# A change to a kernel

A Trainium2 kernel in raw Bass. Each change is traced through the code before it is run; then its result is given, and at the end why.

## The inputs

From the reference program:

~~~python
D_MODEL = 2048
BATCH = 1
SEQ = 512
DEPTH = 1
DEC_BATCH = 8
DEC_SEQ = 1
PAST_LEN = 256
PAGE_SIZE = 128
HEAD_DIM = 64
N_HEADS = 16
D_ATTN = N_HEADS * HEAD_DIM
D_CONV = D_MODEL - D_ATTN
CONV_W = 3
DIL_STEPS = 128
DILATIONS = (1, 4, 16)
WINDOWS = tuple(DIL_STEPS * d for d in DILATIONS)
W_MAX = max(WINDOWS)
N_BUCKETS = 32
MAX_EXACT = N_BUCKETS // 2
MAX_DIST = W_MAX
D_FF = ((8 * D_MODEL + 2) // 3 + 255) // 256 * 256
D_PLE = 256
EPS = 1e-6
SPLITS = [D_ATTN, 2 * D_ATTN, 3 * D_ATTN, 3 * D_ATTN + D_CONV, 3 * D_ATTN + 2 * D_CONV]
D_IN = 3 * D_ATTN + 3 * D_CONV
kernel_name = "hymba_dilated_swa_shortconv_step"
_drawn_inputs = setup_inputs
def setup_inputs(seed: int = 0) -> dict:
    key = jax.random.key(seed)
    ks = jax.random.split(key, 24)
    f32 = jnp.float32
    nrm = lambda k, shape, s=1.0: jax.random.normal(k, shape, f32) * s
    gain = lambda k, shape: 1.0 + 0.05 * jax.random.normal(k, shape, f32)
    L_buf = min(W_MAX, PAST_LEN)
    return {
        "x_prompt": nrm(ks[0], (BATCH, SEQ, D_MODEL)),
        "x_sample": nrm(ks[1], (DEC_BATCH, DEC_SEQ, D_MODEL)),
        "p_prompt": nrm(ks[2], (DEPTH, BATCH, SEQ, D_PLE)),
        "p_sample": nrm(ks[3], (DEPTH, DEC_BATCH, DEC_SEQ, D_PLE)),
        "cache_k": nrm(ks[4], (DEPTH, DEC_BATCH, L_buf, N_HEADS, HEAD_DIM)),
        "cache_v": nrm(ks[5], (DEPTH, DEC_BATCH, L_buf, N_HEADS, HEAD_DIM)),
        "state_conv": nrm(ks[6], (DEPTH, DEC_BATCH, CONV_W - 1, D_CONV)),
        "rel_bias": nrm(ks[7], (N_BUCKETS, N_HEADS), 0.5),
        "g_mix": gain(ks[8], (DEPTH, D_MODEL)),
        "w_in": nrm(ks[9], (DEPTH, D_MODEL, D_IN), D_MODEL ** -0.5),
        "q_norm": gain(ks[10], (DEPTH, HEAD_DIM)),
        "k_norm": gain(ks[11], (DEPTH, HEAD_DIM)),
        "conv_w": nrm(ks[12], (DEPTH, CONV_W, D_CONV), CONV_W ** -0.5),
        "g_attn_out": gain(ks[13], (DEPTH, D_ATTN)),
        "g_conv_out": gain(ks[14], (DEPTH, D_CONV)),
        "w_out": nrm(ks[15], (DEPTH, D_ATTN + D_CONV, D_MODEL), (D_ATTN + D_CONV) ** -0.5),
        "g_ffn": gain(ks[16], (DEPTH, D_MODEL)),
        "w_gate": nrm(ks[17], (DEPTH, D_MODEL, D_FF), D_MODEL ** -0.5),
        "w_up": nrm(ks[18], (DEPTH, D_MODEL, D_FF), D_MODEL ** -0.5),
        "w_down": nrm(ks[19], (DEPTH, D_FF, D_MODEL), D_FF ** -0.5),
        "g_ple": gain(ks[20], (DEPTH, D_MODEL)),
        "w_ple_gate": nrm(ks[21], (DEPTH, D_MODEL, D_MODEL), D_MODEL ** -0.5),
        "w_ple_proj": nrm(ks[22], (DEPTH, D_PLE, D_MODEL), D_PLE ** -0.5),
    }
def setup_inputs(seed=0):
    import zlib
    import numpy as np
    out = dict(_drawn_inputs(seed))
    spreads = {}
    factors = {'g_ple': 21.502}
    for name, (base, spread) in spreads.items():
        noise = np.random.default_rng([zlib.crc32(name.encode()), seed]).standard_normal(out[name].shape)
        drawn = base * np.exp(spread * noise) if base else spread * noise
        out[name] = __import__('jax').numpy.asarray(drawn.astype(out[name].dtype))
    for name, factor in factors.items():
        out[name] = (out[name] * factor).astype(out[name].dtype)
    return out
~~~

## The kernel

This version passes the check below. Parts that the changes do not touch are left out, as marked.

~~~python
from contextlib import ExitStack
import numpy as np
import concourse.bass as bass
from concourse import mybir
F32 = mybir.dt.float32
F32R = mybir.dt.float32r
ALU = mybir.AluOpType
ACT = mybir.ActivationFunctionType
X = mybir.AxisListType.X
P = 128
D_MODEL, SEQ, DEC, PAST = 2048, 512, 8, 256
HEADS, HD = 16, 64
D_ATTN = HEADS * HD
D_CONV = D_MODEL - D_ATTN
D_FF, D_PLE = 5632, 256
BUCKETS, MAX_EXACT, MAX_DIST = 32, 16, 2048
DIL_STEPS, DILATIONS = 128, (1, 4, 16)
EPS = 1e-6
MASKED = -1e30
T = SEQ + DEC
HALF = T // 2
KT = D_MODEL // P
KA = D_ATTN // P
KC = D_CONV // P
QB = SEQ // P
KU = 8
UNIT = KU * P
RAW, HILO = 2, 4
CHUNK = 11
CHUNKS = D_FF // P // CHUNK
DOWN = (6, 5)
KCACHE = PAST // P
KP = D_PLE // P
BIAS_W = 640
ROW_W = PAST + 1
V_, K_, Q_, H_, C_, B_ = 2 * D_ATTN, D_ATTN, 0, 3 * D_ATTN, 3 * D_ATTN + 2 * D_CONV, 3 * D_ATTN + D_CONV
KINDS = (V_, K_, Q_, H_, C_, B_)
PAIR_UNITS = 2 * len(KINDS)
U_CONV = KA * PAIR_UNITS
U_ATTN = U_CONV + KT
U_FFN = U_ATTN + KT
CHUNK_UNITS = 4 * CHUNK + 2 * KT
U_PLE = U_FFN + CHUNKS * CHUNK_UNITS
PT = 4
U_GATE = U_PLE + KT // PT
T_CONV = KA * len(KINDS)
T_ATTN = T_CONV + KT
T_FFN = T_ATTN + KT
CHUNK_TILES = 2 * CHUNK + KT
T_PLE = T_FFN + CHUNKS * CHUNK_TILES
T_GATE = T_PLE + KT
ROWS = dict(mix=0, ffn=KT, ple=2 * KT, attn=3 * KT, conv=3 * KT + KA, taps=3 * KT + KA + KC)
ROWS["q"] = ROWS["taps"] + 3 * KC
ROWS["k"] = ROWS["q"] + 1
N_ROWS = ROWS["k"] + 1
SQ_X = KT
SQ_CONV = SQ_X + 2 * (KC + KA - 1)
SQ_ATTN = SQ_X + 2 * (KC + KA)
SQ_FFN = SQ_ATTN + 2 * KT
SQ_PLE = SQ_FFN + 2 * KT
N_X, N_CONV, N_ATTN, N_FFN, N_PLE = range(1, 6)
CONSTANTS = 13
PIECES = 8
XP = KT // PIECES
START_SPLITS = (2, 5, 9, 12)
# ... lines 66 to 81 left out
    def __init__(self, first, per=0, turn=0):
        assert first % HILO == 0 and per % HILO == 0
        self.first, self.per, self.turn = first, per, turn
    def count(self, u):
        return self.turn * self.per + (self.first + u + 1)
    def landed(self, u):
        return self.turn * (16 * self.per // RAW) + 16 * ((self.first + u) // RAW + 1)
def build(nc, x_prompt, x_sample, p_prompt, p_sample, cache_k, cache_v, state_conv, rel_bias, g_mix,
# ... lines 90 to 94 left out
    xt_dram = nc.dram_tensor("xt_dram", (P, KT, T), F32, kind="Internal").ap()
    bias_dram = nc.dram_tensor("bias_dram", (HEADS, BIAS_W), F32, kind="Internal").ap()
    skew_dram = nc.dram_tensor("skew_dram", (HEADS, P, SEQ), F32, kind="Internal").ap()
    row_dram = nc.dram_tensor("row_dram", (KA, DEC, 2, ROW_W), F32, kind="Internal").ap()
    ctx = ExitStack()
    def sem(name):
        return ctx.enter_context(nc.semaphore(name))
    def sb(name, shape, dt=F32, scope=None):
        return (scope or ctx).enter_context(nc.sbuf_tensor(name, shape, dt))
# ... lines 104 to 108 left out
    hid = sb("hid", [P, KT, T])
# ... lines 110 to 119 left out
    row = tmp[0:2 * DEC, 3, 0:ROW_W]
    conv, gate_t, sq, qk_rstd = (tmp[:, n, :] for n in range(4))
# ... lines 122 to 126 left out
    mix = ExitStack()
# ... lines 128 to 138 left out
    small_nat = sb("small_nat", [DEC + 2, 3, P], scope=mix)
    u_t = sb("u_t", [P, 2 + T], scope=mix)
    skew = sb("skew", [P, 2, SEQ], scope=mix)
    prob = sb("prob", [P, 2, SEQ], scope=mix)
    pthi = sb("pthi", [P, QB, 2, P], F32R, mix)
    ptlo = sb("ptlo", [P, QB, 2, P], F32R, mix)
    stats = sb("stats", [P, 4], scope=mix)
    kv = sb("kv", [P, DEC * KCACHE, P], scope=mix)
    qkv_s = sb("qkv_s", [P, 3, DEC], scope=mix)
    kq_s = sb("kq_s", [P, DEC], scope=mix)
    kq_pair = sb("kq_pair", [P, DEC, 2], scope=mix)
    key_sc = sb("key_sc", [P, KCACHE, 2 * DEC], scope=mix)
    row_bias = sb("row_bias", [2 * DEC, ROW_W], scope=mix)
    row_stats = sb("row_stats", [2 * DEC, 4], scope=mix)
    new_diag = sb("new_diag", [2 * DEC, 2 * DEC], scope=mix)
    p_cols = sb("p_cols", [P, 3, 2 * DEC], scope=mix)
    out_s = sb("out_s", [P, DEC, 2], scope=mix)
    mix.close()
    start = ExitStack()
    x_nat = sb("x_nat", [P, QB, D_MODEL], scope=start)
    xs_nat = sb("xs_nat", [DEC, D_MODEL], scope=start)
# ... lines 160 to 174 left out
    before = ExitStack()
# ... lines 176 to 183 left out
    acc = ctx.enter_context(nc.psum_tensor("acc", [P, 2, 2, 512], F32))
    aux = ctx.enter_context(nc.psum_tensor("aux", [P, 4, 512], F32))
    BANK_S, BANK_D, BANK_T, BANK_O = range(4)
    def halves(tile):
        return tile.rearrange("p (h t) -> p h t", h=2)
    def acc_of(slot):
        return acc[:, slot, :, 0:HALF]
# ... lines 191 to 194 left out
    s_unit = sem("unit_multiplied")
    s_read = sem("product_read")
    s_x = sem("operand_tile_split")
    s_xhi = sem("operand_hi_written")
    l_rows, l_xs, l_table, l_state = sem("rows_landed"), sem("xs_landed"), sem("table_landed"), sem("state_landed")
# ... lines 200 to 209 left out
    s_nat, s_natsb, s_vhi, s_v2 = sem("nat_transposed"), sem("nat_copied"), sem("v_hi"), sem("v_split")
    s_u, s_tap, s_conv = sem("u_ready"), sem("conv_tap"), sem("conv_ready")
    s_ident, s_sqs, s_zero, s_pad = (sem("identity_cleared"), sem("squares_step"), sem("squares_cleared"),
                                     sem("u_padded"))
    d_v, d_k, d_small = sem("v_stored"), sem("k_stored"), sem("small_stored")
    l_skew = sem("skew_landed")
    s_score, s_biased, s_max, s_nmax, s_exp = (sem("scores"), sem("biased"), sem("row_max"), sem("row_max_negated"),
                                               sem("exponentials"))
    s_rden, s_prob, s_pt, s_pthi, s_pt2, s_pv, s_o = (sem("row_sum_inverted"), sem("probabilities"),
                                                      sem("probs_transposed"), sem("probs_hi"), sem("probs_split"),
                                                      sem("values_weighted"), sem("attention_read"))
    l_kc, l_vc, l_row = sem("cached_k_landed"), sem("cached_v_landed"), sem("row_bias_landed")
    s_qd, s_qb, s_mul, s_key, s_str, s_row, s_sexp, s_pc, s_spv, s_out = (
        sem("q_diagonal"), sem("q_spread"), sem("keys_times_q"), sem("key_scores"), sem("samples_transposed"),
# ... lines 224 to 234 left out
    FIRST = Span(0)
# ... lines 236 to 238 left out
        def load(at, u, w, k0, nk, col, width=P):
            if not (at.first + u < RAW):
                sp.wait_ge(s_wlo, at.count(u) - RAW)
                sp.sem_inc(s_freed, 1)
            sp.dma_start(wraw[:, u % RAW, 0:nk * width].rearrange("p (k m) -> p k m", k=nk),
                         w[k0 * P:(k0 + nk) * P, bass.ds(col, width)].rearrange("(k p) m -> p k m", p=P)
                         ).then_inc(landed[u % RAW], 16)
        def pair(at, j):
            for n, kind in enumerate(KINDS):
                load(at, 2 * n, w_in, 0, KU, j * P + kind)
                load(at, 2 * n + 1, w_in, KU, KU, j * P + kind)
# ... lines 250 to 263 left out
        def chunk_of(first, row0, col0):
            with sp.Fori(0, CHUNK) as f:
                at = Span(first, 4, f)
                for n, w in enumerate((w_gate, w_up)):
                    load(at, 2 * n, w, 0, KU, f * P + col0)
                    load(at, 2 * n + 1, w, KU, KU, f * P + col0)
            with sp.Fori(0, KT // 2) as i:
                at = Span(first + 4 * CHUNK, 4, i)
                for b in range(2):
                    load(at, b, w_down, row0, DOWN[0], i * (2 * P) + b * P)
                for b in range(2):
                    load(at, 2 + b, w_down, row0 + DOWN[0], DOWN[1], i * (2 * P) + b * P)
# ... lines 276 to 285 left out
    def _(pe):
        mm = nc.tensor.matmul
        def unit(at, u, hi, lo, tiles, slot, first, last, ready=None, between=None):
# ... lines 289 to 304 left out
        def spread_sum(lhs, tile):
            for h in range(2):
                done = mm(aux[:, BANK_S + h, 0:HALF], lhs[:, :], tile[:, h * HALF:(h + 1) * HALF], start=True, stop=True)
            return done
        def products(out, hi, lo, rhi, rlo, begin, end):
            mm(out, hi, rhi, start=begin, stop=False)
            mm(out, hi, rlo, start=False, stop=False)
            return mm(out, lo, rhi, start=False, stop=end)
        def attention(a, g):
# ... lines 314 to 338 left out
            if g <= 7:
# ... lines 340 to 343 left out
                else:
                    pe.wait_ge(s_biased, 8 * a + g)
                rows = slice(e * HD, (e + 1) * HD)
                done = products(aux[:, BANK_S, 0:(qb + 1) * P],
                                qhi[rows, qb * P:(qb + 1) * P], qlo[rows, qb * P:(qb + 1) * P],
                                khi[rows, 0:(qb + 1) * P], klo[rows, 0:(qb + 1) * P], True, True)
                done.then_inc(s_score, 1)
            if g in (1, 2):
                if g == 2:
                    pe.wait_ge(s_mul, 2 * a + 1)
                pe.wait_ge(s_qd, 2 * a + g)
                mm(aux[:, BANK_D, :], ones[:, :], qdiag[:, :, :], start=True, stop=True).then_inc(s_qb, 1)
            if g == 5:
                pe.wait_ge(s_key, 4 * a + 4)
                for t in range(KCACHE):
                    nc.tensor.transpose(aux[0:2 * DEC, BANK_D, t * P:(t + 1) * P], key_sc[:, t, :], ident[:, :])
                mm(aux[0:2 * DEC, BANK_D, PAST:PAST + 1], kq_pair[:, :, :], ones[:, 0:1],
                   start=True, stop=True).then_inc(s_str, 1)
            if g == 7:
                pe.wait_ge(s_row, 6 * a + 6)
                mm(aux[:, BANK_D, KCACHE * 2 * DEC:(KCACHE + 1) * 2 * DEC], ones[0:2 * DEC, :], new_diag[:, :],
                   start=True, stop=True)
                for t in range(KCACHE):
                    done = nc.tensor.transpose(aux[:, BANK_D, t * 2 * DEC:(t + 1) * 2 * DEC],
                                               row[:, t * P:(t + 1) * P], ident[0:2 * DEC, 0:2 * DEC])
                done.then_inc(s_str, 1)
# ... lines 370 to 377 left out
        def heads(j, a, g):
            if g == 9:
                if a is not None:
                    pe.wait_ge(s_biased, 8 * a + 8)
                    pe.wait_ge(s_out, 4 * a + 4)
                pe.wait_ge(s_sq, 2 * j + 1)
                spread_sum(headsum, sq).then_inc(s_ssq, 1)
            if g == 10:
                pe.wait_ge(s_root, 2 * j + 1)
                pe.wait_ge(s_sq, 2 * j + 2)
                spread_sum(headsum, sq).then_inc(s_ssq, 1)
                if a is not None:
                    pe.wait_ge(s_pt2, 8 * a + 8)
                    pe.wait_ge(s_o, 2 * a + 2)
                pe.wait_ge(s_read, 6 * j + 3)
                nc.tensor.transpose(aux[0:DEC, BANK_O, 0:P], v_t[:, SEQ:T], ident[:, :])
                for b in range(QB):
                    done = nc.tensor.transpose(aux[:, BANK_T, b * P:(b + 1) * P], v_t[:, b * P:(b + 1) * P], ident[:, :])
                done.then_inc(s_nat, 1)
            if g == 11:
                pe.wait_ge(s_natsb, 5 * j + 2)
                pe.wait_ge(s_qk, 2 * j + 1)
                pe.wait_ge(s_u, j + 1)
                nc.tensor.transpose(aux[0:DEC, BANK_O, P:2 * P], k_t[:, SEQ:T], ident[:, :])
                nc.tensor.transpose(aux[0:DEC + 2, BANK_O, 2 * P:3 * P], u_t[:, SEQ:SEQ + 2 + DEC], ident[:, :])
                for b in range(QB):
                    done = nc.tensor.transpose(aux[:, BANK_T, b * P:(b + 1) * P], k_t[:, b * P:(b + 1) * P], ident[:, :])
                done.then_inc(s_nat, 1)
        def pair(at, j, a):
            for g in range(PAIR_UNITS):
                n = g // 2
                if a is None and g == 1:
                    small_inputs()
                if g % 2 == 0 and (a is not None or n >= 2):
                    pe.wait_ge(s_read, 6 * j + (n - 1))
                if a is None and g == 2:
                    pe.wait_ge(s_cp0, 5)
                unit(at, g, xhi, xlo, range(g % 2 * KU, (g % 2 + 1) * KU), n % 2, g % 2 == 0, g % 2 == 1,
                     (s_x, g * KU + 1) if a is None and g < 2 else None,
                     transpose_later if a is None and g == 0 else None)
                if a is None and g == 4:
                    pe.wait_ge(s_xt, KT)
                    pe.wait_ge(s_sqs, SQ_X)
                    spread_sum(ones, acc_attn).then_inc(s_nsum, 1)
                if a is not None:
                    attention(a, g)
                heads(j, a, g)
        def transpose_x(t):
            if t % XP == 0:
                pe.wait_ge(l_x[t // XP], 16)
            if t >= 4:
                pe.wait_ge(s_xt, t - 3)
            for b in range(QB):
                done = nc.tensor.transpose(aux[:, t % 4, b * P:(b + 1) * P], x_nat[:, b, t * P:(t + 1) * P], ident[:, :])
            done.then_inc(s_tr0, 1)
        def transpose_later(n):
            transpose_x(KU + n)
# ... lines 435 to 483 left out
        def transpose_p():
            pe.wait_ge(l_p, 32)
            for t in range(KP):
                for q in range(QB):
                    nc.tensor.transpose(aux[:, BANK_T + t, q * P:(q + 1) * P], p_nat[:, q, t * P:(t + 1) * P],
                                        ident[:, :])
            for t in range(KP):
                done = nc.tensor.transpose(aux[:, BANK_S, t * DEC:(t + 1) * DEC],
                                           ps_nat[:, t * P:(t + 1) * P], ident[0:DEC, 0:DEC])
            done.then_inc(s_ptr, 1)
        def f_tile(at, c, f, fresh=False):
            for n in range(2):
                pe.wait_ge(s_read, f * 2 + (T_FFN + c * CHUNK_TILES + n - 1))
                for part in range(2):
                    unit(at, 2 * n + part, xhi, xlo, range(part * KU, (part + 1) * KU), n, part == 0, part == 1,
                         (s_x, 2 * KT + 1 + part * KU) if fresh and n == 0 else None)
                    if fresh and n == 0 and part == 0:
                        transpose_p()
                    if fresh and n == 1 and part == 0:
                        pe.wait_ge(s_p2, KP)
                        pe.wait_ge(s_sqs, SQ_FFN)
                        spread_sum(ones, acc_h).then_inc(s_nsum, 1)
# ... lines 506 to 541 left out
        def transpose_y(n):
            pe.wait_ge(s_y, n * 2)
            nc.tensor.transpose(aux[0:DEC, BANK_D, 0:P], y_t[:, SEQ:T], ident[:, :])
            for b in range(QB):
                done = nc.tensor.transpose(aux[:, BANK_S, b * P:(b + 1) * P], y_t[:, b * P:(b + 1) * P], ident[:, :])
            done.then_inc(s_ytr, 1)
# ... lines 548 to 566 left out
    def _(act):
        on = nc.scalar.activation
        def split(at, u):
            act.wait_ge(landed[u % RAW], at.landed(u))
            if not (at.first + u < HILO):
                act.wait_ge(s_unit, at.count(u) - HILO)
            on(whi[:, u % HILO, :], wraw[:, u % RAW, :], ACT.Copy).then_inc(s_whi, 1)
        def root_of(tile, width):
            return on(halves(tile[:, :]), aux_sum, ACT.Sqrt, bias=EPS, scale=1.0 / width)
        def attention(a, g):
            if 1 <= g <= 8:
                c = g - 1
                w = (c % QB + 1) * P
                act.wait_ge(s_pt, 8 * a + (c + 1))
                if c >= 2:
                    act.wait_ge(s_pv, 4 * a + c // 2)
                on(pthi[:, 0:c % QB + 1, c % 2, :], aux[:, BANK_T, 0:w].rearrange("p (k f) -> p k f", f=P), ACT.Copy
                   ).then_inc(s_pthi, 1)
            if g <= 7:
                w = (g % QB + 1) * P
                act.wait_ge(s_nmax, 8 * a + (g + 1))
                on(prob[:, g % 2, 0:w], prob[:, g % 2, 0:w], ACT.Exp, bias=stats[:, 1:2],
                   accum_out=stats[:, 2:3]).then_inc(s_exp, 1)
            if g == 5:
                act.wait_ge(s_row, 6 * a + 3)
                on(row[:, :], row[:, :], ACT.Exp, bias=row_stats[:, 1:2], accum_out=row_stats[:, 2:3]
                   ).then_inc(s_sexp, 1)
        def q_hi(j):
            act.wait_ge(s_qk, 2 * j + 2)
            on(qhi[:, :], q_t[:, 0:SEQ], ACT.Copy).then_inc(s_qkhi, 1)
        def heads(j, a, g, last):
            if g == 7:
                if a is not None:
                    act.wait_ge(s_ssq, 2 * j)
                act.wait_ge(s_read, 6 * j + 3)
                on(sq[:, :], k_t[:, :], ACT.Square).then_inc(s_sq, 1)
            if g == 9:
                act.wait_ge(s_ssq, 2 * j + 1)
                if a is not None:
                    act.wait_ge(s_qk, 2 * j)
                root_of(qk_rstd, HD).then_inc(s_root, 1)
                act.wait_ge(s_read, 6 * j + 3)
                on(sq[:, :], q_t[:, :], ACT.Square).then_inc(s_sq, 1)
                act.wait_ge(s_qk, 2 * j + 1)
                if a is not None:
                    act.wait_ge(s_score, 8 * a + 8)
                on(khi[:, :], k_t[:, 0:SEQ], ACT.Copy).then_inc(s_qkhi, 1)
            if g == 10:
                act.wait_ge(s_ssq, 2 * j + 2)
                root_of(qk_rstd, HD).then_inc(s_root, 1)
                act.wait_ge(s_nat, 2 * j + 1)
                if a is not None:
                    act.wait_ge(d_v, 16 * j)
                    act.wait_ge(d_small, 64 * j)
                on(v_nat[:, :, :], aux[:, BANK_T, :].rearrange("p (b f) -> p b f", b=QB), ACT.Copy).then_inc(s_natsb, 1)
                on(small_nat[0:DEC, 0, :], aux[0:DEC, BANK_O, 0:P], ACT.Copy).then_inc(s_natsb, 1)
                if a is not None:
                    act.wait_ge(s_pv, 4 * a + 4)
                act.wait_ge(s_natsb, 5 * j + 1)
                on(vhi[:, :, :], v_nat[:, :, :], ACT.Copy).then_inc(s_vhi, 1)
                if not last:
                    q_hi(j)
            if g == 11:
                act.wait_ge(s_nat, 2 * j + 2)
                if a is not None:
                    act.wait_ge(d_k, 16 * j)
                on(k_nat[:, :, :], aux[:, BANK_T, :].rearrange("p (b f) -> p b f", b=QB), ACT.Copy).then_inc(s_natsb, 1)
                on(small_nat[0:DEC, 1, :], aux[0:DEC, BANK_O, P:2 * P], ACT.Copy).then_inc(s_natsb, 1)
                on(small_nat[0:DEC + 2, 2, :], aux[0:DEC + 2, BANK_O, 2 * P:3 * P], ACT.Copy).then_inc(s_natsb, 1)
        def pair(at, j, a, last=False):
            for g in range(PAIR_UNITS):
                split(at, g + HILO)
                if a is None and g == 4:
                    act.wait_ge(s_nsum, N_X)
                    root_of(rstd, D_MODEL).then_inc(s_nroot, 1)
                if a is not None:
                    attention(a, g)
                heads(j, a, g, last)
        def operand_hi(m, source, gain):
            return on(xhi[:, m, :], source, ACT.Copy, scale=cols[:, bass.ds(gain, 1)])
        act.dma_start(mix_rows[:, :], g_mix[0].rearrange("(t p) -> t p", p=P)).then_inc(l_mix, 16)
        for g in range(1, PIECES):
            at_g = slice(g * XP * P, (g + 1) * XP * P)
            act.dma_start(x_nat[:, :, at_g], x_prompt[0, :, at_g].rearrange("(b p) f -> p b f", p=P)
                          ).then_inc(l_x[g], 16)
            if g == 1:
                act.dma_start(xs_nat[:, :], x_sample[:, 0, :]).then_inc(l_xs, 16)
        act.wait_ge(s_tr0, 1)
        on(cols[:, 0:KT], acc[:, 1, 1, 0:KT], ACT.Copy).then_inc(s_cp0, 1)
        act.wait_ge(s_tr0, 2)
        on(hid[:, :, SEQ:T], acc[:, 1, 0, 0:KT * DEC].rearrange("p (t b) -> p t b", b=DEC), ACT.Copy).then_inc(s_cp0, 1)
        def square_x(t):
            if t >= 4:
                act.wait_ge(s_sqs, t - 3)
            act.wait_ge(s_xt, t + 1)
            on(tmp[:, t % 4, :], hid[:, t, :], ACT.Square).then_inc(s_xsq, 1)
# ... lines 663 to 673 left out
        on(cols[:, KT:N_ROWS], acc[:, 1, 1, 384:384 + N_ROWS - KT], ACT.Copy).then_inc(s_cp0, 1)
        on(state_t[:, :, :], acc[:, 1, 0, 384:512].rearrange("p (t b) -> p t b", t=KC), ACT.Copy).then_inc(s_cp0, 1)
        on(bias_sb.rearrange("h (a w) -> h a w", a=2), acc[0:HEADS, 1, :, 0:BIAS_W // 2], ACT.Copy).then_inc(s_cp0, 1)
        pair(FIRST, 0, None)
        with act.Fori(0, KA - 2) as a:
            pair(Span(PAIR_UNITS, PAIR_UNITS, a), a + 1, a)
        pair(Span((KA - 1) * PAIR_UNITS), KA - 1, KA - 2, last=True)
        at = Span(U_CONV)
        act.wait_ge(s_unit, U_CONV - 1)
        for c in range(KC):
            act.wait_ge(s_conv, c + 1)
            operand_hi(c, hid[:, KA + c, :], ROWS["conv"] + c).then_inc(s_xhi, 1)
        q_hi(KA - 1)
        for i in range(KT):
            split(at, i + HILO)
            if i == 0:
                act.wait_ge(s_nsum, N_CONV)
                on(rstd[:, 0:HALF], aux[:, BANK_D, 0:HALF], ACT.Sqrt, bias=EPS, scale=1.0 / D_CONV)
                on(rstd[:, HALF:T], aux[:, BANK_O, 0:HALF], ACT.Sqrt, bias=EPS, scale=1.0 / D_CONV).then_inc(s_nroot, 1)
            if 1 <= i <= PAIR_UNITS:
                attention(KA - 1, i - 1)
            if i < KA - 1:
                operand_hi(KC + i, hid[:, i, :], ROWS["attn"] + i).then_inc(s_xhi, 1)
            if i == 11:
                act.wait_ge(s_o, 2 * KA)
                act.wait_ge(s_out, 4 * KA)
                operand_hi(KT - 1, hid[:, KA - 1, :], ROWS["attn"] + KA - 1).then_inc(s_xhi, 1)
            if i == 14:
                act.wait_ge(s_nsum, N_ATTN)
# ... lines 703 to 756 left out
        def copy_y(n, slot):
            act.wait_ge(s_ytr, n)
            on(y_nat[:, slot, :, :], aux[:, BANK_S, :].rearrange("p (b f) -> p b f", b=QB), ACT.Copy).then_inc(s_ycp, 1)
            on(ys_nat[:, slot, :], aux[0:DEC, BANK_D, 0:P], ACT.Copy).then_inc(s_ycp, 1)
# ... lines 761 to 786 left out
    def _(dve):
        V = nc.vector
        def split(at, u):
            dve.wait_ge(s_whi, at.count(u))
            V.tensor_tensor(wlo[:, u % HILO, :], wraw[:, u % RAW, :], whi[:, u % HILO, :].bitcast(F32),
                            ALU.subtract).then_inc(s_wlo, 1)
        def scaled(out, slot, by):
            return V.tensor_tensor(halves(out), acc_of(slot), halves(by[:, :]), ALU.mult)
        def operand_lo(m, source, gain):
            return V.scalar_tensor_tensor(xlo[:, m, :], source, cols[:, bass.ds(gain, 1)],
                                          xhi[:, m, :].bitcast(F32), ALU.mult, ALU.subtract)
        def attention(a, g):
            if g == 0:
                diagonals(a, 0)
            if 1 <= g <= 8:
# ... lines 802 to 804 left out
                V.tensor_tensor(ptlo[:, 0:c % QB + 1, c % 2, :], aux[:, BANK_T, 0:w].rearrange("p (k f) -> p k f", f=P),
                                pthi[:, 0:c % QB + 1, c % 2, :].bitcast(F32), ALU.subtract).then_inc(s_pt2, 1)
            if g == 5 or g == 9:
                e = (g - 5) // 4
                dve.wait_ge(s_pv, 4 * a + 2 * (e + 1))
                V.tensor_copy(hid[e * HD:(e + 1) * HD, a, 0:SEQ], aux[e * HD:(e + 1) * HD, BANK_O, :]).then_inc(s_o, 1)
            if g <= 7:
# ... lines 812 to 815 left out
                if g >= 2:
                    dve.wait_ge(s_pt, 8 * a + (g - 1))
                dve.wait_ge(s_score, 8 * a + (g + 1))
                V.scalar_tensor_tensor(buf, aux[:, BANK_S, 0:w], HD ** -0.5, skew[:, e, SEQ - w:SEQ],
                                       ALU.mult, ALU.add).then_inc(s_biased, 1)
                dve.wait_ge(s_biased, 8 * a + (g + 1))
                V.tensor_reduce(stats[:, 0:1], buf, X, ALU.max).then_inc(s_max, 1)
                dve.wait_ge(s_max, 8 * a + (g + 1))
                V.tensor_scalar(stats[:, 1:2], stats[:, 0:1], -1.0, None, ALU.mult).then_inc(s_nmax, 1)
            if g <= 7:
                buf = prob[:, g % 2, 0:(g % QB + 1) * P]
                dve.wait_ge(s_exp, 8 * a + (g + 1))
                V.reciprocal(stats[:, 3:4], stats[:, 2:3]).then_inc(s_rden, 1)
                dve.wait_ge(s_rden, 8 * a + (g + 1))
                V.tensor_scalar(buf, buf, stats[:, 3:4], None, ALU.mult).then_inc(s_prob, 1)
            if g == 1:
                dve.wait_ge(s_qb, 2 * a + 1)
                dve.wait_ge(l_kc, 16 * a + 16)
                keys_times_q(0).then_inc(s_mul, 1)
                diagonals(a, 1)
            if g == 2:
                dve.wait_ge(s_qb, 2 * a + 2)
                keys_times_q(1).then_inc(s_mul, 1)
            if g == 3:
                dve.wait_ge(s_mul, 2 * a + 2)
                for t in range(KCACHE):
                    V.tensor_reduce(key_sc[:, t, :].rearrange("p (b e) -> p b e", b=DEC),
                                    kv.rearrange("p (b t) (e d) -> p b t e d", t=KCACHE, e=2)[:, :, t, :, :],
                                    X, ALU.add).then_inc(s_key, 1)
                V.tensor_tensor(kq_s[:, :], qkv_s[:, 0, :], qkv_s[:, 1, :], ALU.mult).then_inc(s_key, 1)
                dve.wait_ge(s_key, 4 * a + 3)
                V.tensor_tensor(kq_pair[:, :, :], kq_s[:, :].unsqueeze(2).broadcast_to([P, DEC, 2]),
                                half_mask[:, :].unsqueeze(1).broadcast_to([P, DEC, 2]), ALU.mult).then_inc(s_key, 1)
            if g == 5:
                dve.wait_ge(l_row, 16 * a + 16)
                dve.wait_ge(s_str, 2 * a + 1)
                V.scalar_tensor_tensor(row[:, :], aux[0:2 * DEC, BANK_D, 0:ROW_W], HD ** -0.5, row_bias[:, :],
                                       ALU.mult, ALU.add).then_inc(s_row, 1)
                dve.wait_ge(s_row, 6 * a + 1)
                V.tensor_reduce(row_stats[:, 0:1], row[:, :], X, ALU.max).then_inc(s_row, 1)
                dve.wait_ge(s_row, 6 * a + 2)
                V.tensor_scalar(row_stats[:, 1:2], row_stats[:, 0:1], -1.0, None, ALU.mult).then_inc(s_row, 1)
            if g == 6:
                dve.wait_ge(s_sexp, a + 1)
                V.reciprocal(row_stats[:, 3:4], row_stats[:, 2:3]).then_inc(s_row, 1)
                dve.wait_ge(s_row, 6 * a + 4)
                V.tensor_scalar(row[:, :], row[:, :], row_stats[:, 3:4], None, ALU.mult).then_inc(s_row, 1)
                dve.wait_ge(s_row, 6 * a + 5)
                V.tensor_scalar(new_diag[:, :], ident[0:2 * DEC, 0:2 * DEC], row[:, PAST:PAST + 1], None,
                                ALU.mult).then_inc(s_row, 1)
            if g == 7:
                dve.wait_ge(s_str, 2 * a + 2)
                V.tensor_copy(p_cols.rearrange("p t c -> p (t c)"), aux[:, BANK_D, 0:3 * 2 * DEC]).then_inc(s_pc, 1)
            if g == 8:
                dve.wait_ge(s_pc, a + 1)
                V.tensor_tensor(out_s[:, :, :], qkv_s[:, 2, :].unsqueeze(2).broadcast_to([P, DEC, 2]),
                                p_cols[:, KCACHE, :].rearrange("p (b e) -> p b e", b=DEC), ALU.mult).then_inc(s_out, 1)
                dve.wait_ge(s_out, 4 * a + 1)
                dve.wait_ge(s_spv, a + 1)
# ... lines 875 to 879 left out
        def diagonals(a, e):
            dve.wait_ge(s_cols, 3 * a + 3)
            V.tensor_tensor(qdiag[:, :, :], ident[:, :].unsqueeze(1).broadcast_to([P, 4, P]),
                            qkv_s[:, 0, 4 * e:4 * e + 4].unsqueeze(2).broadcast_to([P, 4, P]),
                            ALU.mult).then_inc(s_qd, 1)
        def keys_times_q(e):
            part = kv.rearrange("p (b t) f -> p b t f", t=KCACHE)[:, 4 * e:4 * e + 4, :, :]
            return V.tensor_tensor(part, part, aux[:, BANK_D, :].rearrange("p (b f) -> p b f", b=4)
                                   .unsqueeze(2).broadcast_to([P, 4, KCACHE, P]), ALU.mult)
        def norm_q(j):
            norm_head(q_t, ROWS["q"], 2 * j + 1)
            V.tensor_copy(qkv_s[:, 0, :], q_t[:, SEQ:T]).then_inc(s_cols, 1)
            V.tensor_copy(qkv_s[:, 2, :], v_t[:, SEQ:T]).then_inc(s_cols, 1)
            dve.wait_ge(s_vhi, j + 1)
            V.tensor_tensor(vlo[:, :, :], v_nat[:, :, :], vhi[:, :, :].bitcast(F32), ALU.subtract).then_inc(s_v2, 1)
            dve.wait_ge(s_qkhi, 2 * j + 2)
            V.tensor_tensor(qlo[:, :], q_t[:, 0:SEQ], qhi[:, :].bitcast(F32), ALU.subtract).then_inc(s_qk2, 1)
        def heads(j, a, g, last):
# ... lines 898 to 939 left out
                def tap(t):
                    return cols[:, bass.ds(j + (ROWS["taps"] + t * KC), 1)]
# ... lines 942 to 954 left out
            if g == 11:
# ... lines 956 to 959 left out
                if a is None:
                    dve.wait_ge(d_spill, 64)
                V.tensor_tensor(hid[:, j + KA, :], conv[:, :], gate_t[:, :], ALU.mult).then_inc(s_conv, 1)
        def norm_head(tile, gain, n):
            dve.wait_ge(s_root, n + 1)
            V.reciprocal(qk_rstd[:, :], qk_rstd[:, :]).then_inc(s_inv, 1)
            dve.wait_ge(s_inv, n + 1)
            V.scalar_tensor_tensor(tile[:, :], tile[:, :], cols[:, gain:gain + 1], qk_rstd[:, :],
                                   ALU.mult, ALU.mult).then_inc(s_qk, 1)
            dve.wait_ge(s_qk, n + 1)
        def pair(at, j, a, last=False):
            for g in range(PAIR_UNITS):
                split(at, g + HILO)
                if a is not None:
                    attention(a, g)
                heads(j, a, g, last)
        V.memset(ones[:, :], 1.0).then_inc(s_const, 1)
        V.memset(rel[BUCKETS:BUCKETS + 1, :], 1.0).then_inc(s_const, 1)
        V.memset(acc_conv, 0.0).then_inc(s_const, 1)
        V.memset(acc_attn, 0.0).then_inc(s_const, 1)
        for e in range(2):
            for d in range(2):
                V.memset(headsum[e * HD:(e + 1) * HD, d * HD:(d + 1) * HD], float(e == d)).then_inc(s_const, 1)
                V.memset(half_mask[e * HD:(e + 1) * HD, d:d + 1], float(e == d)).then_inc(s_const, 1)
        for t in range(KT):
# ... lines 985 to 987 left out
            gain = cols[:, ROWS["mix"] + t:ROWS["mix"] + t + 1]
            V.tensor_scalar(xhi[:, t, :], hid[:, t, :], gain, None, ALU.mult).then_inc(s_xhi, 1)
            dve.wait_ge(s_xhi, t + 1)
            operand_lo(t, hid[:, t, :], ROWS["mix"] + t).then_inc(s_x, 1)
            if t in START_SPLITS:
                split(FIRST, START_SPLITS.index(t))
        dve.wait_ge(s_const, CONSTANTS)
        pair(FIRST, 0, None)
        with dve.Fori(0, KA - 2) as a:
            pair(Span(PAIR_UNITS, PAIR_UNITS, a), a + 1, a)
        pair(Span((KA - 1) * PAIR_UNITS), KA - 1, KA - 2, last=True)
        at = Span(U_CONV)
        for c in range(KC):
            dve.wait_ge(s_xhi, KT + c + 1)
            operand_lo(c, hid[:, KA + c, :], ROWS["conv"] + c).then_inc(s_x, 1)
        norm_q(KA - 1)
        for i in range(KT):
            m = (KA + i) % KT
            split(at, i + HILO)
            if 1 <= i <= PAIR_UNITS:
                attention(KA - 1, i - 1)
            if i < KA - 1 or i == 11:
                t = min(i, KA - 1)
                dve.wait_ge(s_xhi, KT + KC + t + 1)
                operand_lo(KC + t, hid[:, t, :], ROWS["attn"] + t).then_inc(s_x, 1)
            if i == 0:
                dve.wait_ge(s_nroot, N_CONV)
                V.reciprocal(rstd[:, :], rstd[:, :]).then_inc(s_ninv, 1)
                dve.wait_ge(s_ninv, N_CONV)
            dve.wait_ge(s_unit, U_CONV + i + 1)
            if i > 0:
                dve.wait_ge(s_h, i)
            scaled(act_t[:, :], i % 2, rstd).then_inc(s_read, 1)
            dve.wait_ge(s_read, T_CONV + i + 1)
            dve.wait_ge(l_res[i % 2], 16 * (i // 2 + 1))
            V.tensor_tensor(hid[:, m, :], act_t[:, :], res[:, i % 2, :], ALU.add).then_inc(s_h, 1)
            if i == KT - 1:
                dve.wait_ge(s_nroot, N_ATTN)
                V.reciprocal(rstd_attn[:, :], rstd_attn[:, :]).then_inc(s_ninv, 1)
        dve.wait_ge(s_ninv, N_ATTN)
        for part in range(2):
            with dve.Fori(0, 2) as i:
                at = Span(U_ATTN + 8 * part, 4, i)
                for b in range(4):
                    m = i * 4 + (8 * part + b)
                    split(at, b + HILO)
                    dve.wait_ge(s_unit, m + (U_ATTN + 1))
                    dve.wait_ge(s_h, m + KT)
                    scaled(act_t[:, :], b % 2, rstd_attn).then_inc(s_read, 1)
                    dve.wait_ge(s_read, m + (T_ATTN + 1))
                    V.tensor_tensor(hid[:, m, :], act_t[:, :], hid[:, m, :], ALU.add).then_inc(s_h, 1)
                    if part == 0:
                        dve.wait_ge(s_xhi, m + (2 * KT + 1))
                        operand_lo(m, hid[:, m, :], m + ROWS["ffn"]).then_inc(s_x, 1)
        for m in range(KT // 2, KT):
            dve.wait_ge(s_xhi, 2 * KT + m + 1)
# ... lines 1044 to 1129 left out
    def _(pool):
        G = nc.gpsimd
        def apart():
            pool.sem_inc(s_passed, 1)
        def add_squares(total, tile, before):
            pool.wait_ge(s_sqs, before)
            G.tensor_tensor(gsq[:, :], tile, tile, ALU.mult).then_inc(s_sqs, 1)
            pool.wait_ge(s_sqs, before + 1)
            G.tensor_tensor(total, total, gsq[:, :], ALU.add).then_inc(s_sqs, 1)
        def load_keys(a):
            pool.dma_start(kv[:, :, :], cache_k[0].rearrange("b (t p) h d -> p (b t) (h d)", p=P)[
                :, :, bass.ts(a, P)]).then_inc(l_kc, 16)
        def load_bias(a):
            pool.dma_start(row_bias[:, :], row_dram[a].rearrange("b e i -> (b e) i")).then_inc(l_row, 16)
        def load_skew(a):
            pool.dma_start(skew[:, :, :], skew_dram[bass.ds(a * 2, 2)].rearrange("e p y -> p e y")).then_inc(l_skew, 16)
        def load_values(a):
            pool.wait_ge(s_key, 4 * a + 2)
            apart()
            pool.dma_start(kv[:, :, :], cache_v[0].rearrange("b (t p) h d -> p (b t) (h d)", p=P)[
                :, :, bass.ts(a, P)]).then_inc(l_vc, 16)
        def attention(a):
            load_values(a)
            pool.wait_ge(s_row, 6 * a + 1)
            apart()
            load_bias(a + 1)
            pool.wait_ge(s_spv, a + 1)
            apart()
            load_keys(a + 1)
            pool.wait_ge(s_biased, 8 * a + 8)
            apart()
            load_skew(a + 1)
            pool.wait_ge(s_o, 2 * a + 2)
            pool.wait_ge(s_out, 4 * a + 4)
            add_squares(acc_attn, hid[:, a, :], 4 * a + (SQ_X + 2))
# ... lines 1165 to 1186 left out
        def gains(name, count, source):
            first = ROWS[name] - KT
            pool.dma_start(gain_rows[first:first + count, :], source).then_inc(l_rows, 16)
# ... lines 1190 to 1211 left out
        def store_skew(first, last):
            shifted = bias_dram[first:last, P - 1:P - 1 + SEQ]
            shifted = bass.AP(tensor=shifted.tensor, offset=shifted.offset,
                              ap=[[BIAS_W, last - first], [-1, P], [1, SEQ]])
            pool.dma_start(skew_dram[first:last], shifted).then_inc(d_skew, 16)
# ... lines 1217 to 1232 left out
        for n in range(1, KA):
            pool.wait_ge(s_unit, 7 + min(n, 4))
            store_skew(2 * n, 2 * n + 2)
        pool.dma_start(conv_sample[0, :, 0, :], state_conv[0, :, 1, :]).then_inc(d_state, 16)
        store_rows(0)
        pool.wait_ge(s_conv, 1)
        add_squares(acc_conv, hid[:, KA, :], SQ_X)
        pool.wait_ge(d_skew, 16 * KA)
        with pool.Fori(0, KA - 1) as a:
            attention(a)
            store_rows(a + 1)
            pool.wait_ge(s_conv, a + 2)
            add_squares(acc_conv, hid[:, a + (KA + 1), :], 4 * a + (SQ_X + 4))
        for i in range(KT):
            if i < 2:
                pool.wait_ge(s_conv, KC)
            else:
                pool.wait_ge(s_h, i - 1)
            pool.dma_start(res[:, i % 2, :], xt_dram[:, (KA + i) % KT, :]).then_inc(l_res[i % 2], 16)
            if i == 3:
                load_values(KA - 1)
            if i == 12:
                pool.wait_ge(s_o, 2 * KA)
                pool.wait_ge(s_out, 4 * KA)
                add_squares(acc_attn, hid[:, KA - 1, :], SQ_CONV)
        G.memset(acc_h, 0.0).then_inc(s_zero, 1)
# ... lines 1259 to 1286 left out
def kernel(**inputs):
# ... lines 1288 to 1295 left out
    args = [nc.dram_tensor(n, a.shape, mybir.dt.from_np(a.dtype), kind="ExternalInput").ap()
# ... lines 1297 to 1300 left out
    args += [nc.dram_tensor(f"out_{n}", s, F32, kind="ExternalOutput").ap() for n, s in outs.items()]
# ... lines 1302 to 1305 left out
~~~

## The check

Each version is built for the chip and then run in the instruction-level simulator with its race detector on. The run must end, and the outputs must be finite and agree with the reference within bounds. A version can fail by a data race, a semaphore race, a deadlock, NaN or inf, wrong values, a read of memory that it has not written, or a refusal by the build. The simulator fills memory that was never written with NaN and refuses most reads of bytes that still belong to an earlier tile.

## Change 1, to the kernel above

~~~diff
--- before.py
+++ after.py
@@ -642,15 +642,21 @@
                 if a is not None:
                     attention(a, g)
                 heads(j, a, g, last)
+                if last and g == 10:
+                    act.wait_ge(s_unit, U_CONV - 1)
+                    for c in range(KC - 1):
+                        act.wait_ge(s_conv, c + 1)
+                        conv_hi(c)
+        def conv_hi(c):
+            operand_hi(c, hid[:, KA + c, :], ROWS["conv"] + c).then_inc(s_xhi, 1)
         def operand_hi(m, source, gain):
             return on(xhi[:, m, :], source, ACT.Copy, scale=cols[:, bass.ds(gain, 1)])
         act.dma_start(mix_rows[:, :], g_mix[0].rearrange("(t p) -> t p", p=P)).then_inc(l_mix, 16)
+        act.dma_start(xs_nat[:, :], x_sample[:, 0, :]).then_inc(l_xs, 16)
         for g in range(1, PIECES):
             at_g = slice(g * XP * P, (g + 1) * XP * P)
             act.dma_start(x_nat[:, :, at_g], x_prompt[0, :, at_g].rearrange("(b p) f -> p b f", p=P)
                           ).then_inc(l_x[g], 16)
-            if g == 1:
-                act.dma_start(xs_nat[:, :], x_sample[:, 0, :]).then_inc(l_xs, 16)
         act.wait_ge(s_tr0, 1)
         on(cols[:, 0:KT], acc[:, 1, 1, 0:KT], ACT.Copy).then_inc(s_cp0, 1)
         act.wait_ge(s_tr0, 2)
@@ -679,10 +685,8 @@
             pair(Span(PAIR_UNITS, PAIR_UNITS, a), a + 1, a)
         pair(Span((KA - 1) * PAIR_UNITS), KA - 1, KA - 2, last=True)
         at = Span(U_CONV)
-        act.wait_ge(s_unit, U_CONV - 1)
-        for c in range(KC):
-            act.wait_ge(s_conv, c + 1)
-            operand_hi(c, hid[:, KA + c, :], ROWS["conv"] + c).then_inc(s_xhi, 1)
+        act.wait_ge(s_conv, KC)
+        conv_hi(KC - 1)
         q_hi(KA - 1)
         for i in range(KT):
             split(at, i + HILO)
@@ -822,12 +826,6 @@
                 V.tensor_reduce(stats[:, 0:1], buf, X, ALU.max).then_inc(s_max, 1)
                 dve.wait_ge(s_max, 8 * a + (g + 1))
                 V.tensor_scalar(stats[:, 1:2], stats[:, 0:1], -1.0, None, ALU.mult).then_inc(s_nmax, 1)
-            if g <= 7:
-                buf = prob[:, g % 2, 0:(g % QB + 1) * P]
-                dve.wait_ge(s_exp, 8 * a + (g + 1))
-                V.reciprocal(stats[:, 3:4], stats[:, 2:3]).then_inc(s_rden, 1)
-                dve.wait_ge(s_rden, 8 * a + (g + 1))
-                V.tensor_scalar(buf, buf, stats[:, 3:4], None, ALU.mult).then_inc(s_prob, 1)
             if g == 1:
                 dve.wait_ge(s_qb, 2 * a + 1)
                 dve.wait_ge(l_kc, 16 * a + 16)
@@ -846,6 +844,12 @@
                 dve.wait_ge(s_key, 4 * a + 3)
                 V.tensor_tensor(kq_pair[:, :, :], kq_s[:, :].unsqueeze(2).broadcast_to([P, DEC, 2]),
                                 half_mask[:, :].unsqueeze(1).broadcast_to([P, DEC, 2]), ALU.mult).then_inc(s_key, 1)
+            if g <= 7:
+                buf = prob[:, g % 2, 0:(g % QB + 1) * P]
+                dve.wait_ge(s_exp, 8 * a + (g + 1))
+                V.reciprocal(stats[:, 3:4], stats[:, 2:3]).then_inc(s_rden, 1)
+                dve.wait_ge(s_rden, 8 * a + (g + 1))
+                V.tensor_scalar(buf, buf, stats[:, 3:4], None, ALU.mult).then_inc(s_prob, 1)
             if g == 5:
                 dve.wait_ge(l_row, 16 * a + 16)
                 dve.wait_ge(s_str, 2 * a + 1)
@@ -973,6 +977,12 @@
                 if a is not None:
                     attention(a, g)
                 heads(j, a, g, last)
+                if last and g == 10:
+                    for c in range(KC - 1):
+                        conv_lo(c)
+        def conv_lo(c):
+            dve.wait_ge(s_xhi, KT + c + 1)
+            operand_lo(c, hid[:, KA + c, :], ROWS["conv"] + c).then_inc(s_x, 1)
         V.memset(ones[:, :], 1.0).then_inc(s_const, 1)
         V.memset(rel[BUCKETS:BUCKETS + 1, :], 1.0).then_inc(s_const, 1)
         V.memset(acc_conv, 0.0).then_inc(s_const, 1)
@@ -997,19 +1007,11 @@
             pair(Span(PAIR_UNITS, PAIR_UNITS, a), a + 1, a)
         pair(Span((KA - 1) * PAIR_UNITS), KA - 1, KA - 2, last=True)
         at = Span(U_CONV)
-        for c in range(KC):
-            dve.wait_ge(s_xhi, KT + c + 1)
-            operand_lo(c, hid[:, KA + c, :], ROWS["conv"] + c).then_inc(s_x, 1)
+        conv_lo(KC - 1)
         norm_q(KA - 1)
         for i in range(KT):
             m = (KA + i) % KT
             split(at, i + HILO)
-            if 1 <= i <= PAIR_UNITS:
-                attention(KA - 1, i - 1)
-            if i < KA - 1 or i == 11:
-                t = min(i, KA - 1)
-                dve.wait_ge(s_xhi, KT + KC + t + 1)
-                operand_lo(KC + t, hid[:, t, :], ROWS["attn"] + t).then_inc(s_x, 1)
             if i == 0:
                 dve.wait_ge(s_nroot, N_CONV)
                 V.reciprocal(rstd[:, :], rstd[:, :]).then_inc(s_ninv, 1)
@@ -1021,6 +1023,12 @@
             dve.wait_ge(s_read, T_CONV + i + 1)
             dve.wait_ge(l_res[i % 2], 16 * (i // 2 + 1))
             V.tensor_tensor(hid[:, m, :], act_t[:, :], res[:, i % 2, :], ALU.add).then_inc(s_h, 1)
+            if 1 <= i <= PAIR_UNITS:
+                attention(KA - 1, i - 1)
+            if i < KA - 1 or i == 11:
+                t = min(i, KA - 1)
+                dve.wait_ge(s_xhi, KT + KC + t + 1)
+                operand_lo(KC + t, hid[:, t, :], ROWS["attn"] + t).then_inc(s_x, 1)
             if i == KT - 1:
                 dve.wait_ge(s_nroot, N_ATTN)
                 V.reciprocal(rstd_attn[:, :], rstd_attn[:, :]).then_inc(s_ninv, 1)
~~~

### Trace

**Step 1. The hunks in order.**
- ACT `pair`: at `last and g == 10` it waits `s_unit`, then `s_conv`, and writes xhi tiles 0..6 from hid 8..14 (`s_xhi`). `conv_hi` is new.
- ACT start: the `xs_nat` DMA (`l_xs`) is issued ahead of the x_nat pieces.
- ACT after the last pair: only `conv_hi(KC - 1)` remains, behind `s_conv >= KC`.
- DVE `attention`: the softmax normalisation (stats, prob, `s_exp`, `s_rden`, `s_prob`) goes behind the g = 1, 2, 3 blocks (kv, qdiag, key_sc, BANK_D).
- DVE `pair`: `conv_lo` for c = 0..6 at g = 10, `conv_lo(7)` afterwards (xlo, `s_x`).
- DVE convolution phase: `attention(KA - 1, i - 1)` and the attention `operand_lo` go behind the read of acc, the `l_res` wait and the hid addition.

**Step 2. Are xhi tiles 0..6 free at g = 10 of the last pair?** The last pair is Span(84), and U_CONV = 8 * 12 = 96. ACT waits `s_unit >= 95`, so units 0..94 are complete. Unit 94 is g = 10, with tiles `range(0, 8)`. Unit 95 is g = 11 and reads tiles 8..15. Tiles 0..6 therefore have no reader left among the pair units. Tile 7 is written later on the same queue, behind the same wait.

**Step 3. Are their sources ready, and can the early wait block?** `conv_hi(6)` needs `s_conv >= 7`. DVE gives one increment per j at g = 11, so j = 6 supplies the seventh before the last pair begins. Unit 94 needs wlo of unit 94, which DVE splits at g + 4 = 10, that is g = 6. On ACT, `split(at, 14)` already waits 84 + 15 - 4 = 95, the same number as the added wait. DVE at g = 10 waits for `s_xhi` 17..23, which ACT raises after its own g = 10 head work. Parts of `heads` are left out on DVE. The printed ACT waits there are `s_ssq` 16, `s_nat` 15, `d_v`, `d_small`, `s_pv` and its own `s_natsb`; none names an increment that `conv_lo` would hold back. The order of `s_xhi` and `s_x` is still conv 0..7, then attention tiles.

**Step 4. Names and the xs_nat load.** `conv_hi` and `conv_lo` are local functions defined before the first call of `pair`. The operands are those of the removed loops. The xs_nat DMA has its own semaphore, `l_xs`, and a destination separate from x_nat, and it had no wait in front of it before. Its place on the ACT queue is not relied on by a count.

**Step 5. Does the later normalisation starve PE at g = 1 or g = 2?** For g = 1, DVE waits `s_qb >= 2a + 1`. PE raises it after `s_qd >= 2a + 1`, given by `diagonals(a, 0)` at g = 0, and after its g = 1 scores. Lines 314 to 338 are left out; the printed ACT wait `s_pt, 8 * a + (c + 1)` with c = g - 1 puts the transpose of block 0 at g = 1, for which the probabilities of g = 0 suffice. For g = 2, PE needs `s_mul` 2a + 1 and `s_qd` 2a + 2, both given at DVE g = 1. At g = 3 the block waits only for `s_mul` and its own `s_key`. Nothing printed there needs `s_prob` of the current g.

**Step 6. Are stats or prob overwritten meanwhile?** ACT's exponential of g + 1 writes stats column 2 after `s_nmax` of g + 1, which DVE raises only in its next iteration, behind the normalisation of g. The reciprocal still waits for `s_exp`, and the multiply for `s_rden`. The keys work touches kv, qdiag and key_sc, not these columns. The second `diagonals` overwrites qdiag behind `s_qb >= 2a + 1`, when PE's first read is complete.

**Step 7. Convolution phase: which waits now stand before `attention(7, i - 1)`?** They are `s_unit >= 96 + i + 1`, `s_h >= i`, `s_read`, and `dve.wait_ge(l_res[i % 2], 16 * (i // 2 + 1))`. The `s_unit` number adds nothing: ACT's `split(at, i + HILO)` waits 96 + i + 5 - 4 = 97 + i, and DVE's split already follows it through `s_whi`. The `s_h` and `s_read` waits are for DVE's own increments. The `l_res` wait depends on Pool, which is the new dependence.

**Step 8. Can Pool always supply `l_res` first?** Run by hand:
- i = 0, 1: Pool waits `s_conv >= 8` and loads res slots 0 and 1. DVE i = 0 needs `l_res[0]` 16, i = 1 needs `l_res[1]` 16. Both arrive; DVE then runs attention(7, 0).
- i = 2: Pool waits `s_h >= 1`, loads slot 0. DVE needs `l_res[0]` 32, then runs attention(7, 1).
- i = 3: Pool waits `s_h >= 2`, loads slot 1. DVE needs `l_res[1]` 32, then runs attention(7, 2).
- Still inside i = 3, Pool calls `load_values(KA - 1)`, whose first line is `pool.wait_ge(s_key, 4 * a + 2)`, with a = 7: 30.

**Step 9. Who raises `s_key` to 30?** Each a gives four increments, all in DVE's `if g == 3` block: two reductions, kq_s, kq_pair. After a = 0..6 the value is 28. The 29th and 30th come from attention(7, 3), called at i = 4 because g = i - 1.

**Step 10. What does DVE wait for at i = 4 before that call?** `l_res[0] >= 16 * (4 // 2 + 1) = 48`. The increments of `l_res[0]` are the res DMAs for i = 0, 2, 4, so 32 is reached without i = 4. The i = 4 DMA stands in Pool's program after `load_values(KA - 1)`, hence behind `s_key >= 30`. Pool waits for DVE's attention(7, 3), and DVE waits for Pool's fifth res load. In the old order attention(7, 3) came before the `l_res` wait at i = 4, so `s_key` reached 30 and Pool went on. The move closes a cycle of two.

**Step 11. Could another increment break the cycle?** The only printed increment of `l_res` is the Pool DMA in this loop, and its count, 16 per use of a slot, matches the DVE wait exactly. The only printed `s_key` increments are the four counted, matching 4a + 2 and 4a + 4. Timing cannot help, since both are program order on one queue each. ACT and PE then stall for want of DVE's s_nmax and s_read.

**Step 12. Remaining places in the loop.** hid[:, m] for m = 0..6 is overwritten at i = 8..14, after `operand_lo` read tile t = m at i = 0..6. Tile 7 is read at i = 11 and overwritten at i = 15. These orders would hold, but i = 4 is never passed.

**Step 13. Weighing.** The early convolution operands, the xs_nat load and the later normalisation show no printed fault. The cycle at i = 4, DVE on `l_res[0] >= 48` and Pool on `s_key >= 30`, is met on every schedule. The forecast is a deadlock in the convolution part of the output projection.

Verdict before the run: it deadlocks (chance of passing: 2 in 100).

### Result

The version deadlocked.

~~~text
DeadlockException: Deadlock detected!
simulate(): machine quiescent with 10 timeline(s) still parked — deadlock:
  Core 0: DVE waits for PL, PL waits for DVE.
  The program has branches, so an instruction said to be still to come may never run.
  Core 0: DVE is stuck at I-8183 (TensorTensor, kernel.py:1025): residual_landed0 (Sem184) is 32 and must be >= 48. PL I-9549 (DMACopy, kernel.py:1259) would add 16, but comes 2 instructions after I-9546, where PL is stuck; 5 more instructions would add to it.
  Core 0: PL is stuck at I-9546 (EventSemaphore, just before kernel.py:1157): key_scores (Sem174) is 28 and must be >= 30. DVE I-8194 (TensorReduce, kernel.py:840) would add 1, but comes 6 instructions after I-8183, where DVE is stuck; 3 more instructions would add to it.
  Core 0: SP is stuck at I-290 (EventSemaphore, just before kernel.py:243): weights_split (Sem103) is 105 and must be >= 106. DVE I-8206 (TensorTensor, kernel.py:795) would add 1, but comes 13 instructions after I-8183, where DVE is stuck; 66 more instructions would add to it.
  Core 0: PE is stuck at I-2714 (EventSemaphore, just before kernel.py:336): probs_split (Sem165)
~~~

## Trying a fix

Steps 8 to 10 found this cycle: DVE waits for residual_landed0 at 48 and has 32, and PL waits for key_scores at 30 and has 28. Pool must issue the i = 4 residual load before `load_values(KA - 1)`; this keeps the new DVE order.

~~~diff
--- before.py
+++ after.py
@@ -1258,5 +1258,5 @@
                 pool.wait_ge(s_h, i - 1)
             pool.dma_start(res[:, i % 2, :], xt_dram[:, (KA + i) % KT, :]).then_inc(l_res[i % 2], 16)
-            if i == 3:
+            if i == 4:
                 load_values(KA - 1)
             if i == 12:
~~~

At i = 4 Pool needs only `s_h` 3, so `l_res[0]` reaches 48. DVE then runs attention(7, 3), `s_key` passes 30 and Pool goes on to i = 5, which needs `s_h` 4. The block at i = 12 follows its residual load, so DVE can finish attention by then. The cached values land later, but their first use likely lies at g = 8. The remaining risk is a left-out wait on PE or DVE in the tail. Chance of passing: 88 in 100.

The patched version passed the check.

The run confirms that the check passes with `if i == 4:`; the patched version was not run on a chip. The patch cures the fault and keeps every move of the change. It gives up the place of the cached-values load ahead of the residual load of i = 4; the cached-values load now stands behind it. That these values are first used at g = 8 was a guess at left-out lines, and the pass does not prove it.

## Why change 1 failed

The rule comes from the code: two queues that each wait for an increment standing behind the other's parked wait never get it. Before the change, `attention(KA - 1, i - 1)` stood ahead of the `l_res` wait of the same trip, so DVE raised `s_key` while Pool was still parked in `load_values(KA - 1)`.

A chip would hang too: the Trainium skill's page "Debugging Trainium Hangs" names an unsatisfiable set of semaphore waits as a usual cause.

The trace in hindsight. Steps 7 to 10 decided it, and their counts hold. Step 11 is false in "ACT and PE then stall for want of DVE's s_nmax and s_read": the message has PE stuck on `probs_split`, which is `s_pt2`. ACT's wait is not shown.

Step 3 rests partly on left-out lines of `heads`, step 5 on those of PE `attention`. The failing run reached i = 4, so the early convolution operands and the later normalisation did not block before it. The patched version keeps both moves and passed, which bears out steps 3 and 5 for the whole run.

To carry over. When work that raises a semaphore is moved behind a wait for another queue's increment, check at every trip, with real counts, whether that queue first waits for the moved work's increments.
